# A change to a kernel

A Trainium2 kernel in Tile for eight cores. Each change is traced through the code before it is run; then its result is given, and at the end why.

## The inputs

From the reference program:

~~~python
D_MODEL = 1024
BATCH = 1
SEQ = 1024
DEPTH = 2
N_MIXERS = 2
N_LRU_LAYERS = (DEPTH + 1) // 2
N_SB_LAYERS = DEPTH // 2
LRU_HEADS = max(4, D_MODEL // 64)
LRU_BLOCK = max(16, (((4 * D_MODEL) // 3) // LRU_HEADS) // 16 * 16)
LRU_WIDTH = LRU_HEADS * LRU_BLOCK
LRU_C = 8.0
CONV_WIDTH = 4
SB_HEAD_DIM = 64
SB_HEADS = max(4, D_MODEL // SB_HEAD_DIM)
SB_WIDTH = SB_HEADS * SB_HEAD_DIM
Q_BLOCK = 128
RMS_EPS = 1e-6
kernel_name = "hybrid_rglru_stickbreaking_trunk"
_drawn_inputs = setup_float32
def setup_float32(seed: int = 0) -> dict:
    key = jax.random.key(0)
    ks = jax.random.split(key, 12)
    f32 = jnp.float32
    x = jax.random.normal(ks[0], (BATCH, SEQ, D_MODEL), f32)
    norm_g = 1.0 + 0.02 * jax.random.normal(ks[1], (DEPTH, D_MODEL), f32)
    final_norm_g = 1.0 + 0.02 * jax.random.normal(ks[2], (D_MODEL,), f32)
    lru_w_in = jax.random.normal(ks[3], (N_LRU_LAYERS, D_MODEL, 2 * LRU_WIDTH), f32) * D_MODEL ** -0.5
    lru_conv_w = jax.random.normal(ks[4], (N_LRU_LAYERS, CONV_WIDTH, LRU_WIDTH), f32) * CONV_WIDTH ** -0.5
    lru_conv_b = 0.01 * jax.random.normal(ks[5], (N_LRU_LAYERS, LRU_WIDTH), f32)
    lru_w_gates = jax.random.normal(ks[6], (N_LRU_LAYERS, LRU_HEADS, LRU_BLOCK, 2 * LRU_BLOCK), f32) * LRU_BLOCK ** -0.5
    lru_b_gates = 0.01 * jax.random.normal(ks[7], (N_LRU_LAYERS, LRU_HEADS, 2 * LRU_BLOCK), f32)
    u = jax.random.uniform(ks[8], (N_LRU_LAYERS, LRU_WIDTH), f32, minval=0.9, maxval=0.999)
    a0 = u ** (1.0 / LRU_C)
    lru_lambda = jnp.log(a0) - jnp.log1p(-a0)
    lru_w_out = jax.random.normal(ks[9], (N_LRU_LAYERS, LRU_WIDTH, D_MODEL), f32) * LRU_WIDTH ** -0.5
    sb_w_in = jax.random.normal(ks[10], (N_SB_LAYERS, D_MODEL, 4 * SB_WIDTH), f32) * D_MODEL ** -0.5
    sb_w_out = jax.random.normal(ks[11], (N_SB_LAYERS, SB_WIDTH, D_MODEL), f32) * SB_WIDTH ** -0.5
    return {"x": x, "norm_g": norm_g, "final_norm_g": final_norm_g,
            "lru_w_in": lru_w_in, "lru_conv_w": lru_conv_w, "lru_conv_b": lru_conv_b,
            "lru_w_gates": lru_w_gates, "lru_b_gates": lru_b_gates, "lru_lambda": lru_lambda,
            "lru_w_out": lru_w_out, "sb_w_in": sb_w_in, "sb_w_out": sb_w_out}
def setup_float32(seed=0):
    import zlib
    import numpy as np
    out = dict(_drawn_inputs(seed))
    spreads = {}
    factors = {'norm_g': 3.594, 'final_norm_g': 2.784, 'lru_b_gates': 8.0}
    for name, (base, spread) in spreads.items():
        noise = np.random.default_rng([zlib.crc32(name.encode()), seed]).standard_normal(out[name].shape)
        drawn = base * np.exp(spread * noise) if base else spread * noise
        out[name] = __import__('jax').numpy.asarray(drawn.astype(out[name].dtype))
    for name, factor in factors.items():
        out[name] = (out[name] * factor).astype(out[name].dtype)
    return out
def setup_inputs():
    return {k: jnp.asarray(v).astype(jnp.bfloat16) for k, v in setup_float32(0).items()}
~~~

## The kernel

This version passes the check below.

~~~python
from concourse import mybir
import concourse.bass as bass
from concourse.libnrt import (
    TRN2_NUM_CORES_PER_NODE,
    PhysicalAddress,
    get_dma_mask_from_physical,
    logical_to_physical_core_id,
)
BF = mybir.dt.bfloat16
F32 = mybir.dt.float32
AF = mybir.ActivationFunctionType
OP = mybir.AluOpType
GROUPS = [list(range(8))]
ALL = ("core_a", "core_b", "hbm")
EPS = 1e-6
BIG = 30000.0
def input_shard_spec():
    return {
        "lru_conv_w": (None, None, ALL),
        "lru_conv_b": (None, ALL),
        "lru_w_gates": (None, ALL, None, None),
        "lru_b_gates": (None, ALL, None),
        "lru_lambda": (None, ALL),
    }
def kernel(tc, ins, outs):
    nc = tc.nc
    V, S, G, T, SY = nc.vector, nc.scalar, nc.gpsimd, nc.tensor, nc.sync
    out = outs[0][0]
    x = ins["x"][0]
    from contextlib import ExitStack
    es = ExitStack()
    with es:
        wp = es.enter_context(tc.sbuf_pool(name="wp", bufs=1))
        wo1 = wp.tile([128, 10, 1024], BF, name="wo1")
        wo2 = wp.tile([128, 8, 1024], BF, name="wo2")
        sbw = wp.tile([128, 8, 512], BF, name="sbw")
        sbr = sbw
        h2T = [[wp.tile([128, 8, 2, 128], BF, name=f"h2T{f}{i}") for i in range(2)] for f in range(2)]
        rB = [wp.tile([128, 8, 65], F32, name=f"rB{f}") for f in range(2)]
        rbo = [wp.tile([128, 65], F32, name=f"rbo{f}") for f in range(2)]
        vr = [wp.tile([128, 4], F32, name=f"vr{f}") for f in range(2)]
        x2b = [[wp.tile([128, 256], BF, name=f"x2b{f}{i}") for i in range(2)] for f in range(2)]
        h2o = [[wp.tile([128, 2, 128], BF, name=f"h2o{f}{i}") for i in range(2)] for f in range(2)]
        xown = wp.tile([128, 2, 512], BF, name="xown")
        x2 = [wp.tile([128, 512], F32, name=f"x2{f}") for f in range(2)]
        fg = wp.tile([128, 512], BF, name="fg")
        sel2 = wp.tile([128, 128], F32, name="sel2")
        yg = [wp.tile([80, 8, 2, 64], BF, name=f"yg{f}") for f in range(2)]
        og = [wp.tile([128, 8, 64], BF, name=f"og{c}") for c in range(2)]
        ob = [wp.tile([128, 512], BF, name=f"ob{c}") for c in range(2)]
        sq2 = wp.tile([128, 512], BF, name="sq2")
        ident = wp.tile([128, 128], BF, name="ident")
        identf = wp.tile([128, 128], F32, name="identf")
        negtri = wp.tile([128, 128], BF, name="negtri")
        selw = wp.tile([128, 255], BF, name="selw")
        ygr = [wp.tile([128, 5, 2, 64], BF, name=f"ygr{f}") for f in range(2)]
        ogr = [wp.tile([128, 8, 64], BF, name=f"ogr{c}") for c in range(2)]
        kA = wp.tile([128, 2, 1024], BF, name="kA")
        qA = wp.tile([128, 2, 1024], BF, name="qA")
        mhalf = wp.tile([128, 8], F32, name="mhalf")
        stat2 = wp.tile([128, 8], F32, name="stat2")
        prm = wp.tile([128, 28], F32, name="prm")
        prmb = wp.tile([128, 28], BF, name="prmb")
        lru = ExitStack()
        lp = lru.enter_context(tc.sbuf_pool(name="lp", bufs=1))
        psm = lru.enter_context(tc.psum_pool(name="psm", bufs=5))
        pst = lru.enter_context(tc.psum_pool(name="pst", bufs=3))
        xs = [lp.tile([128, 1024], BF, name=f"x{i}") for i in range(8)]
        xT = [lp.tile([128, 8, 512], BF, name=f"xT{i}") for i in range(2)]
        wir = [lp.tile([128, 8, 160], BF, name=f"wir{i}") for i in range(2)]
        wx = lp.tile([128, 8, 2, 128], BF, name="wx")
        wc = lp.tile([128, 8, 128], BF, name="wc")
        rstdB = [lp.tile([128, 512], F32, name=f"rstdB{i}") for i in range(2)]
        xbs = [lp.tile([80, 1040], BF, name=f"xbs{i}") for i in range(2)]
        xc = [lp.tile([96, 1024], BF, name=f"xc{i}") for i in range(2)]
        wg = lp.tile([96, 2, 160], BF, name="wg")
        praw = [lp.tile([n, 128], BF, name=f"praw{i}") for i, n in enumerate((8, 2, 10, 8))]
        L = lp.tile([80, 2], F32, name="L")
        m4L = lp.tile([80, 2], F32, name="m4L")
        p2L = lp.tile([80, 2], F32, name="p2L")
        diag = lp.tile([80, 8, 80], BF, name="diag")
        ssq = [lp.tile([128, 4], F32, name=f"ssq{i}") for i in range(2)]
        rs = [lp.tile([128, 4], F32, name=f"rs{i}") for i in range(2)]
        thg = [lp.tile([80, 512], BF, name=f"thg{h}") for h in range(2)]
        junk = lp.tile([128, 512], BF, name="junk")
        sqj = lp.tile([128, 1024], BF, name="sqj")
        def quad(name, dt):
            return [[lp.tile([80, 512], dt, name=f"{name}{h}{f}") for f in range(2)] for h in range(2)]
        thr, thi, av = quad("thr", F32), quad("thi", BF), quad("av", F32)
        Wv = thr
        sg, p1, qq = quad("sg", BF), quad("p1", BF), quad("qq", BF)
        gs = [[lp.tile([96, 512], BF, name=f"gs{h}{f}") for f in range(2)] for h in range(2)]
        hh, sW = quad("hh", BF), quad("sW", BF)
        def warm(n):
            pw = psm.tile([128, 512], F32, name="pw", tag="m")
            for _ in range(n):
                T.matmul(pw[:], lhsT=junk[:, 0:128], rhs=junk[:], start=True, stop=True)
        ms = ExitStack()
        ms.enter_context(tc.manual_schedule())
        V.memset(ident[:], 1.0)
        V.memset(praw[1][:], 0.0)
        V.memset(praw[2][:], 0.0)
        V.memset(junk[:], 0.0)
        S.dma_start(out=praw[1][0:2, 0:80], in_=ins["lru_lambda"][0].rearrange("(h p) -> h p", p=80))
        S.activation(L[:], junk[0:80, 0:2], AF.Softplus)
        for i in range(4):
            SY.dma_start(out=xs[i][:], in_=x[128 * i:128 * i + 128, :])
        SY.dma_start(out=praw[0][:], in_=ins["norm_g"][0].rearrange("(k p) -> k p", p=128))
        SY.dma_start(out=praw[2][0:8, 0:80], in_=ins["lru_conv_w"][0].rearrange("k (h p) -> (k h) p", p=80))
        SY.dma_start(out=praw[2][8:10, 0:80], in_=ins["lru_conv_b"][0].rearrange("(h p) -> h p", p=80))
        pid = G.partition_id()
        G.affine_select(out=ident[:], in_=ident[:], pattern=[[1, 128]], base=0, channel_multiplier=-1,
                        compare_op=OP.is_equal, fill=0.0)
        def load_wi(p):
            G.dma_start(out=wir[p][:, :, 0:160], in_=ins["lru_w_in"][0][:, bass.ds(pid * 160 + 1280 * p, 160)].rearrange("(k p) c -> p k c", p=128))
        load_wi(0)
        load_wi(1)
        G.memset(mhalf[:], -0.5)
        G.memset(xc[0][64:96], 1.0)
        G.memset(xc[1][64:96], 1.0)
        V.memset(wx[:, :, :, 80:96], 0.0)
        def selects():
            G.memset(negtri[:], -1.0)
            G.affine_select(out=negtri[:], in_=negtri[:], pattern=[[-1, 128]], base=0, channel_multiplier=1,
                            compare_op=OP.is_gt, fill=0.0)
            for h in range(2):
                rows = slice(64 - 64 * h, 96 - 64 * h)
                G.memset(kA[rows, h], -1.0)
                G.affine_select(out=kA[rows, h].rearrange("p (j s) -> p j s", s=128),
                                in_=kA[rows, h].rearrange("p (j s) -> p j s", s=128),
                                pattern=[[-1, 8], [0, 128]], base=0, channel_multiplier=1,
                                compare_op=OP.is_gt, fill=0.0)
        def load_sbw(w):
            G.dma_start(out=sbr[:, :, 128 * w:128 * w + 128],
                        in_=ins["sb_w_in"][0][:, bass.ds(pid * 128 + 1024 * w, 128)].rearrange("(k p) c -> p k c", p=128))
        V.tensor_copy(identf[:], ident[:])
        V.tensor_copy(sel2[:], ident[:])
        V.tensor_copy(sel2[0:64, 64:128], ident[0:64, 0:64])
        V.tensor_copy(sel2[64:128, 0:64], ident[64:128, 64:128])
        V.memset(xbs[0][:, 0:3], 0.0)
        V.memset(xbs[1][:, 0:3], 0.0)
        warm(5)
        def rsqrt(dst, src, n):
            V.tensor_scalar(out=src, in0=src, scalar1=1.0 / 1024.0, scalar2=EPS, op0=OP.mult, op1=OP.add)
            G.tensor_tensor(out=dst, in0=src, in1=mhalf[:, 0:n], op=OP.pow)
        def SQ(i):
            S.activation(sqj[:], xs[i][:], AF.Square, accum_out=ssq[i // 4][:, i % 4:i % 4 + 1])
        def TR(i):
            pt = pst.tile([128, 8, 128], BF, name="pt")
            for k in range(8):
                T.transpose(pt[:, k], xs[i][:, 128 * k:128 * k + 128], ident[:])
            V.tensor_copy(xT[i // 4][:, :, 128 * (i % 4):128 * (i % 4) + 128], pt[:])
        def BC(hf):
            pb = psm.tile([128, 512], F32, name="pb", tag="m")
            for i in range(4):
                T.matmul(pb[:, 128 * i:128 * i + 128], lhsT=rs[hf][:, i:i + 1].to_broadcast([128, 128]),
                         rhs=identf[:], start=True, stop=True)
            V.tensor_copy(rstdB[hf][:], pb[:])
        lhs = {(0, 0): lambda k: wx[:, k, 0, 0:80], (0, 1): lambda k: wx[:, k, 0, 0:112], (1, 0): lambda k: wx[:, k, 1],
               (1, 1): lambda k: wx[:, k, 1, 0:112], (2, 0): lambda k: wc[:, k], (2, 1): lambda k: wc[:, k]}
        rows = {(0, 0): 80, (0, 1): 112, (1, 0): 128, (1, 1): 112, (2, 0): 128, (2, 1): 128}
        def inproj(w, hf, bc=None, ps=None, ks=range(8)):
            if ps is None:
                ps = psm.tile([128, 512], F32, name="ps", tag="m")
            for k in ks:
                T.matmul(ps[0:rows[w, hf]], lhsT=lhs[w, hf](k), rhs=xT[hf][:, k], start=(k == 0), stop=(k == 7))
                if bc is not None and k == 5:
                    BC(bc)
            return ps
        def XBE(ps, h, f):
            V.tensor_tensor(out=xbs[h][:, 3 + 512 * f:3 + 512 * f + 512], in0=ps[0:80], in1=rstdB[f][0:80], op=OP.mult)
        def GX(ps, f, h):
            V.tensor_tensor(out=gs[h][f][64:80], in0=ps[96:112], in1=rstdB[f][96:112], op=OP.mult)
        pcs = {}
        def CONV(h, f, bias=True):
            pc = psm.tile([80, 512], F32, name="pc", tag="m")
            for k in range(4):
                T.matmul(pc[:], lhsT=diag[:, 2 * k + h], rhs=xbs[h][:, 512 * f + k:512 * f + k + 512], start=(k == 0), stop=(k == 3))
            pcs[h, f] = pc
            if bias:
                BIAS(h, f)
        def BIAS(h, f):
            pc = pcs[h, f]
            V.tensor_scalar(out=xc[h][0:80, 512 * f:512 * f + 512], in0=pc[:], scalar1=prm[0:80, 18 + h:19 + h], scalar2=None, op0=OP.add)
        def GATES(h, f):
            t = slice(512 * f, 512 * f + 512)
            pr = psm.tile([80, 512], F32, name="pr", tag="m")
            T.matmul(pr[:], lhsT=wg[0:81, h, 0:80], rhs=xc[h][0:81, t], start=True, stop=True)
            pi = psm.tile([80, 512], F32, name="pi", tag="m")
            T.matmul(pi[:], lhsT=wg[0:81, h, 80:160], rhs=xc[h][0:81, t], start=True, stop=True)
            S.activation(thr[h][f][:], pr[:], AF.Tanh, scale=0.5)
            S.activation(thi[h][f][:], pi[:], AF.Tanh, scale=0.5)
            S.activation(av[h][f][:], thr[h][f][:], AF.Exp, scale=m4L[:, h:h + 1], bias=m4L[:, h:h + 1])
            S.activation(Wv[h][f][:], thr[h][f][:], AF.Tanh, scale=p2L[:, h:h + 1], bias=p2L[:, h:h + 1])
        def P1(h, f):
            t = slice(512 * f, 512 * f + 512)
            G.tensor_scalar(out=thi[h][f][:], in0=thi[h][f][:], scalar1=1.0, scalar2=1.0, op0=OP.mult, op1=OP.add)
            G.tensor_tensor(out=p1[h][f][:], in0=thi[h][f][:], in1=xc[h][0:80, t], op=OP.mult)
        def SQRT(h, f):
            S.activation(sW[h][f][:], Wv[h][f][:], AF.Sqrt, scale=0.25)
        def QQ(h, f):
            V.scalar_tensor_tensor(out=qq[h][f][:], in0=av[h][f][:], scalar=1.0, in1=p1[h][f][:], op0=OP.add, op1=OP.mult)
        def SCAN(h, f):
            V.tensor_tensor(out=qq[h][f][:], in0=sW[h][f][:], in1=qq[h][f][:], op=OP.mult)
            V.tensor_tensor_scan(out=hh[h][f][:], data0=av[h][f][:], data1=qq[h][f][:],
                                 initial=(0.0 if f == 0 else hh[h][0][:, 511:512]), op0=OP.mult, op1=OP.add)
        def GE(pg, h, f):
            r = slice(64 * h, 64 * h + 64)
            V.tensor_tensor(out=gs[h][f][0:64], in0=pg[r], in1=rstdB[f][r], op=OP.mult)
        def TG(h, f):
            if f == 0:
                S.activation(thg[h][:], gs[h][f][0:80], AF.Tanh, scale=0.5)
                G.tensor_scalar(out=thg[h][:], in0=thg[h][:], scalar1=0.5, scalar2=0.5, op0=OP.mult, op1=OP.add)
                G.tensor_tensor(out=sg[h][f][:], in0=thg[h][:], in1=gs[h][f][0:80], op=OP.mult)
            else:
                S.activation(sg[h][f][:], gs[h][f][0:80], AF.Silu)
        def YG(h, f):
            V.tensor_tensor(out=yg[f][:, :, h], in0=hh[h][f][:].rearrange("p (s t) -> p s t", t=64),
                            in1=sg[h][f][:].rearrange("p (s t) -> p s t", t=64), op=OP.mult)
        def foldsb(k):
            V.tensor_scalar(out=sbw[:, k], in0=sbr[:, k], scalar1=prm[:, 20 + k:21 + k], scalar2=None, op0=OP.mult)
        def fold(ks):
            for k in ks:
                V.tensor_scalar(out=wx[:, k, :, 0:80], in0=wir[0][:, k].rearrange("p (h c) -> p h c", h=2), scalar1=prm[:, k:k + 1],
                                scalar2=None, op0=OP.mult)
        def foldg():
            w4 = wir[1][:].rearrange("p k (h c) -> p k h c", h=2)
            for h in range(2):
                V.tensor_tensor(out=wx[:, :, 1 - h, 96:112], in0=w4[:, :, h, 64:80],
                                in1=prmb[:, 0:8].unsqueeze(2).to_broadcast([128, 8, 16]), op=OP.mult)
            V.tensor_copy(wx[:, :, 1, 112:128], wx[:, :, 0, 96:112])
        def foldc():
            w4 = wir[1][:].rearrange("p k (h c) -> p k h c", h=2)
            for k in range(8):
                G.tensor_scalar(out=wc[:, k].rearrange("p (h c) -> p h c", h=2), in0=w4[:, k, :, 0:64], scalar1=prm[:, k:k + 1],
                                scalar2=1.0, op0=OP.mult, op1=OP.mult)
        def small(i, n, lo):
            pp = psm.tile([128, n], BF, name="pp", tag="m")
            T.transpose(pp[:], praw[i][:], ident[0:n, 0:n])
            V.tensor_copy(prm[:, lo:lo + n], pp[:])
            V.tensor_copy(prmb[:, lo:lo + n], pp[:])
        for i in range(4):
            SQ(i)
            if i == 0:
                for m in range(4, 8):
                    SY.dma_start(out=xs[m][:], in_=x[128 * m:128 * m + 128, :])
                SY.dma_start(out=praw[3][:], in_=ins["norm_g"][1].rearrange("(k p) -> k p", p=128))
                SY.dma_start(out=wg[0:80], in_=ins["lru_w_gates"][0].rearrange("h i o -> i h o"))
                SY.dma_start(out=wg[80:81], in_=ins["lru_b_gates"][0].unsqueeze(0))
                for R in range(8):
                    SY.dma_start(out=wo1[16 * R:16 * R + 16],
                                 in_=ins["lru_w_out"][0][R * 160:R * 160 + 160].rearrange("(b a) d -> a b d", a=16))
            TR(i)
            if i == 0:
                small(1, 2, 8)
                S.activation(L[:], prm[0:80, 8:10], AF.Softplus, scale=-1.0)
        small(0, 8, 0)
        warm(1)
        fold(range(5))
        rsqrt(rs[0][:], ssq[0][:], 4)
        fold(range(5, 8))
        for i in range(4, 8):
            SQ(i)
        xh = x.rearrange("(f s) c -> s f c", f=2)
        for n in range(2):
            G.dma_start(out=xown[64 * n:64 * n + 64], in_=xh[bass.ds(pid * 64, 64), :, 512 * n:512 * n + 512])
        for n in range(2):
            SY.dma_start(out=fg[64 * n:64 * n + 64], in_=ins["final_norm_g"][512 * n:512 * n + 512].unsqueeze(0).to_broadcast([64, 512]))
        V.tensor_scalar(out=m4L[:], in0=L[:], scalar1=-4.0, scalar2=None, op0=OP.mult)
        V.tensor_scalar(out=p2L[:], in0=L[:], scalar1=2.0, scalar2=None, op0=OP.mult)
        x00 = inproj(0, 0)
        foldc()
        small(2, 10, 10)
        foldg()
        V.tensor_tensor(out=diag[:], in0=ident[0:80, 0:80].unsqueeze(1).to_broadcast([80, 8, 80]),
                        in1=prmb[0:80, 10:18].unsqueeze(2).to_broadcast([80, 8, 80]), op=OP.mult)
        BC(0)
        XBE(x00, 0, 0)
        x10 = inproj(1, 0)
        CONV(0, 0, False)
        XBE(x10, 1, 0)
        BIAS(0, 0)
        CONV(1, 0)
        load_sbw(0)
        load_sbw(1)
        rsqrt(rs[1][:], ssq[1][:], 4)
        GATES(0, 0)
        P1(0, 0)
        load_sbw(3)
        V.tensor_tensor(out=gs[0][0][64:96], in0=x10[96:128], in1=rstdB[0][96:128], op=OP.mult)
        TR(4)
        GATES(1, 0)
        P1(1, 0)
        gd = psm.tile([128, 512], F32, name="gd", tag="m")
        T.matmul(gd[0:16], lhsT=ident[64:96, 80:96], rhs=gs[0][0][64:96], start=True, stop=True)
        g0 = inproj(2, 0)
        V.tensor_copy(gs[1][0][64:80], gd[0:16])
        TR(5)
        BC(1)
        GE(g0, 0, 0)
        GE(g0, 1, 0)
        TR(6)
        TG(0, 0)
        TG(1, 0)
        TR(7)
        small(3, 8, 20)
        load_sbw(2)
        QQ(0, 0)
        SQRT(0, 0)
        SQRT(1, 0)
        x01 = inproj(0, 1)
        QQ(1, 0)
        SCAN(0, 0)
        YG(0, 0)
        SCAN(1, 0)
        YG(1, 0)
        XBE(x01, 0, 1)
        x11 = inproj(1, 1)
        GX(x01, 1, 1)
        XBE(x11, 1, 1)
        CONV(0, 1)
        GX(x11, 1, 0)
        g1 = inproj(2, 1)
        GATES(0, 1)
        with tc.collective(replica_groups=GROUPS, sems=8,
                           shared_outs=[t[:] for t in (*ygr, *h2T[0], *h2T[1], *rB)]) as cc:
            sA, sH, sR = cc.sems[0:2], cc.sems[2:6], cc.sems[6:8]
            def a2a1(f):
                n = cc.remote_dma_broadcast_einops(ygr[f][:], yg[f][:], remote_sem=sA[f],
                                                   rearrange="R (b a) S h t -> S (R a) b h t", sizes={"a": 16})
                cc.wait_inc(sA[f], n, acquire=[ygr[f][:]])
            def omm(f, i, po):
                for j in range(10):
                    for n in range(2):
                        T.matmul(po[64 * n:64 * n + 64], lhsT=ygr[f][:, j % 5, j // 5],
                                 rhs=wo1[:, j, 512 * n + 256 * i:512 * n + 256 * i + 256], start=(j == 0), stop=(j == 9))
                V.tensor_tensor(out=x2b[f][i][:], in0=po[:], in1=xown[:, f, 256 * i:256 * i + 256], op=OP.add)
            na = {}
            def otr(f, i, pt, eng=S):
                for k in range(2):
                    T.transpose(pt[:, k], x2b[f][i][:, 128 * k:128 * k + 128], ident[:])
                (S.copy if eng is S else V.tensor_copy)(h2o[f][i][:], pt[:])
                na[f, i] = cc.remote_dma_broadcast_einops(h2T[f][i][:], h2o[f][i][:], remote_sem=sH[2 * f + i],
                                                          repeat="R p k t -> S p R k t")
            def ostat(f, po):
                for i in range(2):
                    t = slice(256 * i, 256 * i + 256)
                    V.tensor_tensor(out=x2[f][:, t], in0=po[i][:], in1=xown[:, f, t], op=OP.add)
            def osq(f):
                S.activation(sq2[:], x2[f][:], AF.Square, accum_out=stat2[:, f:f + 1])
            def orstd(f, p1_):
                T.matmul(p1_, lhsT=sel2[:], rhs=stat2[:, f:f + 1], start=True, stop=True)
                V.tensor_scalar(out=stat2[:, f:f + 1], in0=p1_, scalar1=1.0 / 1024.0, scalar2=EPS, op0=OP.mult, op1=OP.add)
                G.tensor_tensor(out=rbo[f][:, 64:65], in0=stat2[:, f:f + 1], in1=mhalf[:, 0:1], op=OP.pow)
            def orB(f, p2_):
                T.matmul(p2_, lhsT=rbo[f][0:64, 64:65].to_broadcast([64, 128]), rhs=identf[0:64, 0:64], start=True, stop=True)
                V.tensor_copy(rbo[f][:, 0:64], p2_)
                n = cc.remote_dma_broadcast_einops(rB[f][:], rbo[f][:], remote_sem=sR[f], repeat="R p t -> S p R t")
                cc.wait_inc(sR[f], n, acquire=[rB[f][:]])
            def hwait(f, i):
                cc.wait_inc(sH[2 * f + i], na[f, i], acquire=[h2T[f][i][:]])
            a2a1(0)
            selects()
            P1(0, 1)
            for k in (0, 1, 4, 5):
                foldsb(k)
            po0 = [psm.tile([128, 256], F32, name="po", tag="m") for _ in range(2)]
            omm(0, 0, po0[0])
            omm(0, 1, po0[1])
            otr(0, 0, pst.tile([128, 2, 128], BF, name="pt2", tag="pt"), V)
            otr(0, 1, pst.tile([128, 2, 128], BF, name="pt2", tag="pt"), V)
            ostat(0, po0)
            osq(0)
            CONV(1, 1)
            pb = psm.tile([128, 512], F32, name="pb0", tag="m")
            orstd(0, pb[:, 0:1])
            GATES(1, 1)
            pb = psm.tile([128, 512], F32, name="pb0", tag="m")
            orB(0, pb[:, 0:64])
            GE(g1, 0, 1)
            GE(g1, 1, 1)
            for k in (2, 3, 6, 7):
                foldsb(k)
            P1(1, 1)
            QQ(0, 1)
            SQRT(0, 1)
            SQRT(1, 1)
            QQ(1, 1)
            TG(0, 1)
            TG(1, 1)
            SCAN(0, 1)
            SCAN(1, 1)
            YG(0, 1)
            YG(1, 1)
            a2a1(1)
            lru.close()
            ap = es.enter_context(tc.sbuf_pool(name="ap", bufs=1))
            ar = es.enter_context(tc.sbuf_pool(name="ar", bufs=6))
            ph = ExitStack()
            pa = es.enter_context(tc.psum_pool(name="pa", bufs=2))
            pz = es.enter_context(tc.psum_pool(name="pz", bufs=2))
            pm = ph.enter_context(tc.psum_pool(name="pm", bufs=2))
            qP = ap.tile([128, 1024], BF, name="qP")
            kP = ap.tile([128, 1024], BF, name="kP")
            vT = ap.tile([128, 8, 128], BF, name="vT")
            sgt = ap.tile([128, 1024], BF, name="sgt")
            gt = ap.tile([128, 1024], BF, name="gt")
            tg = ap.tile([128, 1024], BF, name="tg")
            x3 = [ap.tile([128, 512], F32, name=f"x3{c}") for c in range(2)]
            sr = ap.tile([128, 4], F32, name="sr")
            epst = ap.tile([128, 1], F32, name="epst")
            oall = wo1[:].rearrange("p j d -> p (j d)")[:, 0:7168].rearrange("p (c r d) -> p c r d", c=2, r=7)
            V.memset(epst[:], EPS)
            def proj(w, c, i, ps):
                for k in range(2):
                    for n in range(2):
                        T.matmul(ps[:], lhsT=sbw[:, 4 * n + 2 * i + k, 128 * w:128 * w + 128], rhs=h2T[c][i][:, :, k, 64 * n:64 * n + 64],
                                 start=(i == 0 and k == 0 and n == 0), stop=(i == 1 and k == 1 and n == 1))
                return ps
            def rBc(c):
                return rB[c][:, :, 0:64]
            def c4(ap_):
                return ap_.rearrange("p (r t) -> p r t", t=64)
            def evq(ps, c):
                V.scalar_tensor_tensor(out=c4(qP[:, 512 * c:512 * c + 512]), in0=c4(ps[:]), scalar=0.125, in1=rBc(c), op0=OP.mult, op1=OP.mult)
            def evk(ps, c):
                V.tensor_tensor(out=c4(kP[:, 512 * c:512 * c + 512]), in0=c4(ps[:]), in1=rBc(c), op=OP.mult)
            def evg(ps, c):
                V.tensor_tensor(out=c4(gt[:, 512 * c:512 * c + 512]), in0=c4(ps[:]), in1=rBc(c), op=OP.mult)
            def pad(c):
                for h in range(2):
                    r = slice(64 * h, 64 * h + 64)
                    t = slice(512 * c, 512 * c + 512)
                    V.tensor_copy(qA[r, h, t], qP[r, t])
                    V.tensor_copy(kA[r, h, t], kP[r, t])
            blist = [(c, j) for c in range(2) for j in range(4 * c + 4)]
            blocks = {}
            def geom(c, j):
                lo = max(128 * j, 512 * c)
                return lo, 512 * (c + 1) - lo
            def phase1(c, j):
                lo, w = geom(c, j)
                z = pz.tile([128, 2, 512], F32, name="z", tag="z")
                for h in range(2):
                    r = slice(64 * h, 64 * h + 64)
                    T.matmul(z[:, h, 0:w], lhsT=kP[r, 128 * j:128 * j + 128], rhs=qP[r, lo:lo + w], start=True, stop=True)
                spf = ap.tile([128, 2, w], F32, name=f"spf{c}_{j}")
                sp = ap.tile([128, 2, w], BF, name=f"sp{c}_{j}")
                S.activation(spf[:], z[:, :, 0:w], AF.Softplus)
                if 128 * j >= 512 * c:
                    G.affine_select(out=sp[:, :, 0:128], in_=spf[:, :, 0:128], pattern=[[0, 2], [1, 128]], base=0,
                                    channel_multiplier=-1, compare_op=OP.is_gt, fill=0.0)
                    G.affine_select(out=spf[:, :, 0:128], in_=spf[:, :, 0:128], pattern=[[0, 2], [1, 128]], base=0,
                                    channel_multiplier=-1, compare_op=OP.is_gt, fill=BIG)
                else:
                    G.tensor_copy(sp[:], spf[:])
                blocks[c, j] = (spf, sp)
            def sp1(c, j):
                lo, w = geom(c, j)
                spf, sp = blocks[c, j]
                if 128 * j >= 512 * c and w > 128:
                    V.tensor_copy(sp[:, :, 128:w], spf[:, :, 128:w])
            pR = {}
            def rsum(c):
                pR = pa.tile([128, 512], F32, name="pR", tag="av")
                m = 2 * c + 2
                for j in range(m):
                    for g in range(2):
                        for h in range(2):
                            o = 64 - 64 * h + 32 * g
                            i = j + m * g
                            lo, w = geom(c, i)
                            T.matmul(pR[o:o + 32, 512 - w:512], lhsT=selw[:, 127 - i:159 - i], rhs=blocks[c, i][1][:, h],
                                     start=(j == 0), stop=(j == m - 1))
                for h in range(2):
                    o = 64 - 64 * h
                    if c == 0:
                        V.tensor_copy(qA[o:o + 32, h, 0:256], pR[o:o + 32, 0:256])
                        V.tensor_copy(qA[o:o + 64, h, 256:512], pR[o:o + 64, 256:512])
                    else:
                        V.tensor_copy(qA[o:o + 64, h, 512:1024], pR[o:o + 64])
            pv = {}
            def vproj(j):
                c = j // 4
                if j % 4 == 0:
                    pv[c] = pa.tile([128, 4, 128], F32, name="pv", tag="av")
                m = 0
                for i in range(2):
                    for k in range(2):
                        for n in range(2):
                            for o in range(2):
                                T.matmul(pv[c][64 * o:64 * o + 64, j % 4], lhsT=h2T[c][i][:, 2 * (j % 4) + o, k, 64 * n:64 * n + 64],
                                         rhs=sbw[:, 4 * n + 2 * i + k, 256:384], start=(m == 0), stop=(m == 7))
                            m += 1
            def vev(c):
                V.tensor_copy(vr[c][0:64], rB[c][0:64, 0::2, 64])
                V.tensor_copy(vr[c][64:128], rB[c][64:128, 1::2, 64])
                V.tensor_tensor(out=vT[:, 4 * c:4 * c + 4], in0=pv[c][:], in1=vr[c][:].unsqueeze(2).to_broadcast([128, 4, 128]), op=OP.mult)
            hwait(0, 0)
            hwait(0, 1)
            q0 = pm.tile([128, 512], F32, name="pq", tag="mm")
            k0 = pm.tile([128, 512], F32, name="pq", tag="mm")
            g0 = pa.tile([128, 512], F32, name="pg", tag="av")
            for i in range(2):
                for w, ps in ((0, q0), (1, k0), (3, g0)):
                    proj(w, 0, i, ps)
            evq(q0, 0)
            evk(k0, 0)
            evg(g0, 0)
            V.memset(qA[:], 0.0)
            for j in range(4):
                vproj(j)
            phase1(0, 0)
            phase1(0, 1)
            po1 = [pm.tile([128, 512], F32, name="po1", tag="mm")[:, 0:256] for i in range(2)]
            omm(1, 0, po1[0])
            omm(1, 1, po1[1])
            vev(0)
            zt = pa.tile([128, 2, 512], BF, name="pt1", tag="av")
            for i in range(2):
                otr(1, i, zt[:, i, 0:256].rearrange("p (k t) -> p k t", k=2), V)
            ostat(1, po1)
            osq(1)
            sp1(0, 0)
            sp1(0, 1)
            phase1(0, 2)
            phase1(0, 3)
            pad(0)
            V.memset(selw[:], 0.0)
            V.memset(selw[:, 127:128], 1.0)
            pb = pa.tile([128, 512], F32, name="pb1", tag="av")
            orstd(1, pb[:, 0:1])
            sp1(0, 2)
            hwait(1, 0)
            hwait(1, 1)
            q1 = pm.tile([128, 512], F32, name="pq", tag="mm")
            k1 = pm.tile([128, 512], F32, name="pq", tag="mm")
            proj(0, 1, 0, q1)
            proj(1, 1, 0, k1)
            orB(1, pb[:, 64:128])
            sp1(0, 3)
            for h in range(2):
                o = 64 - 64 * h
                V.tensor_copy(kA[o + 32:o + 64, h], kA[o:o + 32, h])
            G.dma_start(out=wo2[:], in_=ins["sb_w_out"][0].rearrange("(k p) d -> p k d", p=128))
        with tc.collective(replica_groups=GROUPS, sems=5, shared_outs=[*(t[:] for t in ogr), oall]) as cc:
            sO, sF = cc.sems[0:2], cc.sems[2:5]
            proj(0, 1, 1, q1)
            proj(1, 1, 1, k1)
            evq(q1, 1)
            evk(k1, 1)
            for j in range(4, 8):
                vproj(j)
            rsum(0)
            phase1(1, 0)
            phase1(1, 1)
            vev(1)
            g1 = pa.tile([128, 512], F32, name="pg", tag="av")
            for i in range(2):
                proj(3, 1, i, g1)
                for j in range(2 * i + 2, 2 * i + 4):
                    phase1(1, j)
            evg(g1, 1)
            pad(1)
            for j in range(4, 8):
                phase1(1, j)
                sp1(1, j)
            pav, zs = {}, []
            def scores(c, j):
                lo, w = geom(c, j)
                spf, sp = blocks[c, j]
                z = (pz, pz, pz3)[len(zs) % 3].tile([128, 2, 512], F32, name="z2", tag="z")
                zs.append(z)
                for h in range(2):
                    T.matmul(z[:, h, 0:w], lhsT=kA[:, h, 128 * j:128 * j + 128], rhs=qA[:, h, lo:lo + w], start=True, stop=False)
                    T.matmul(z[:, h, 0:w], lhsT=negtri[:], rhs=sp[:, h], start=False, stop=True)
                V.tensor_tensor(out=spf[:], in0=z[:, :, 0:w], in1=spf[:], op=OP.subtract)
                att = ar.tile([128, 2, 512], BF, name="att")
                S.activation(att[:, :, 0:w], spf[:], AF.Exp)
                blocks[c, j] = att
            def av_(c, j):
                lo, w = geom(c, j)
                if c not in pav:
                    pav[c] = pa.tile([128, 512], F32, name="pav", tag="av")
                for h in range(2):
                    T.matmul(pav[c][64 * h:64 * h + 64, 512 - w:512], lhsT=vT[:, j, 64 * h:64 * h + 64], rhs=blocks[c, j][:, h, 0:w],
                             start=(j == 0), stop=(j == 4 * c + 3))
            def ogout(c):
                t = slice(512 * c, 512 * c + 512)
                V.tensor_tensor(out=og[c][:].rearrange("p s t -> p (s t)"), in0=pav[c][:], in1=sgt[:, t], op=OP.mult)
                n = cc.remote_dma_broadcast_einops(ogr[c][:], og[c][:], remote_sem=sO[c], rearrange="R p S t -> S p R t")
                cc.wait_inc(sO[c], n, acquire=[ogr[c][:]])
            def gate(c):
                t = slice(512 * c, 512 * c + 512)
                S.activation(tg[:, t], gt[:, t], AF.Tanh, scale=0.5)
                G.tensor_scalar(out=tg[:, t], in0=tg[:, t], scalar1=0.5, scalar2=0.5, op0=OP.mult, op1=OP.add)
                G.tensor_tensor(out=sgt[:, t], in0=tg[:, t], in1=gt[:, t], op=OP.mult)
            ph.close()
            pz3 = es.enter_context(tc.psum_pool(name="pz3", bufs=1))
            order = [(0, j) for j in range(4)] + [(1, j) for j in range(8)]
            def S_(*idx):
                for i in idx:
                    scores(*order[i])
            def A_(*idx):
                for i in idx:
                    av_(*order[i])
            gate(0)
            S_(0, 1)
            rsum(1)
            S_(2)
            gate(1)
            S_(3)
            A_(0)
            S_(4, 5)
            A_(1, 2)
            S_(6, 7)
            A_(3, 4)
            ogout(0)
            S_(8, 9)
            A_(5, 6)
            S_(10, 11)
            A_(7, 8, 9, 10, 11)
            ogout(1)
            def o2mm(c, po, lo, w):
                for R in range(8):
                    for n in range(2):
                        T.matmul(po[64 * n:64 * n + 64], lhsT=ogr[c][:, R], rhs=wo2[:, R, 512 * n + lo:512 * n + lo + w],
                                 start=(R == 0), stop=(R == 7))
                t = slice(lo, lo + w)
                V.tensor_tensor(out=x3[c][:, t], in0=po, in1=x2[c][:, t], op=OP.add)
            def arms(m, sends, waited):
                for arm in tc.SwitchCoreId([mybir.EngineType.Pool], n=TRN2_NUM_CORES_PER_NODE):
                    rank = arm.logical % 8
                    first = arm.logical - rank
                    phys = [logical_to_physical_core_id(first + r, arm.node_id_4, trn_type="TRN2") for r in range(8)]
                    masks = [get_dma_mask_from_physical(p, phys[0]) for p in phys]
                    if rank == 0:
                        if m == 0:
                            cc.wait_entry_barrier(synchronizes=[oall])
                        c, lo, w = waited
                        cc.wait_inc(sF[m], sum(bin(k).count("1") for k in masks[1:]), acquire=[oall[:, c, :, lo:lo + w]])
                    else:
                        pa_ = PhysicalAddress.from_phys(phys[0], node_id=arm.node_id_4)
                        for sem, c, lo, w in sends:
                            cc.remote_dma(oall[:, c, rank - 1, lo:lo + w], ob[c][:, lo:lo + w], remote_sem=sF[sem],
                                          pid=pa_.pnc, routing_id=pa_.rid, dma_engine_mask=masks[rank])
            def store(c, lo, w):
                for n in range(2):
                    d = slice(512 * n + lo, 512 * n + lo + w)
                    SY.dma_start(out=out[512 * c + 64:512 * c + 512, d].rearrange("(r t) d -> t r d", t=64),
                                 in_=oall[64 * n:64 * n + 64, c, :, lo:lo + w])
            def own(c):
                for n in range(2):
                    SY.dma_start(out=out[512 * c:512 * c + 64, 512 * n:512 * n + 512], in_=ob[c][64 * n:64 * n + 64])
            po = pa.tile([128, 512], F32, name="po2", tag="av")
            o2mm(0, po[:], 0, 512)
            S.activation(sr[:, 2:3], epst[:], AF.Sqrt)
            S.activation(sq2[:], x3[0][:], AF.Square, accum_out=stat2[:, 4:5])
            pb = pz3.tile([128, 2, 512], F32, name="pb3", tag="z")
            T.matmul(pb[:, 0, 0:1], lhsT=sel2[:], rhs=stat2[:, 4:5], start=True, stop=True)
            S.activation(sr[:, 0:1], pb[:, 0, 0:1], AF.Sqrt, bias=epst[:], scale=1.0 / 1024.0)
            V.reciprocal(sr[:, 1:2], sr[:, 0:1])
            V.scalar_tensor_tensor(out=ob[0][:], in0=x3[0][:], scalar=sr[:, 1:2], in1=fg[:], op0=OP.mult, op1=OP.mult)
            for i in range(2):
                t = slice(256 * i, 256 * i + 256)
                po = pz.tile([128, 2, 512], F32, name="po3", tag="z")
                o2mm(1, po[:, 0, 0:256], 256 * i, 256)
                S.activation(sq2[:, t], x3[1][:, t], AF.Square, accum_out=stat2[:, 5 + i:6 + i])
            V.tensor_tensor(out=x3[1][:, 0:256], in0=x3[1][:, 0:256], in1=fg[:, 0:256], op=OP.mult)
            for i in range(2):
                T.matmul(pb[:, 1, 0:1], lhsT=sel2[:], rhs=stat2[:, 5 + i:6 + i], start=(i == 0), stop=(i == 1))
            S.activation(sr[:, 2:3], pb[:, 1, 0:1], AF.Sqrt, bias=epst[:], scale=1.0 / 1024.0)
            V.reciprocal(sr[:, 3:4], sr[:, 2:3])
            V.tensor_scalar(out=ob[1][:, 0:256], in0=x3[1][:, 0:256], scalar1=sr[:, 3:4], scalar2=None, op0=OP.mult)
            V.scalar_tensor_tensor(out=ob[1][:, 256:512], in0=x3[1][:, 256:512], scalar=sr[:, 3:4], in1=fg[:, 256:512], op0=OP.mult, op1=OP.mult)
            arms(0, [(0, 0, 0, 512)], (0, 0, 512))
            arms(1, [(1, 1, 0, 256), (2, 1, 256, 256)], (1, 0, 256))
            arms(2, [], (1, 256, 256))
        own(0)
        own(1)
        store(0, 0, 512)
        store(1, 0, 256)
        store(1, 256, 256)
        ms.close()
~~~

## The check

Each version is built for the chip and then run in the instruction-level simulator with its race detector on. The run must end, and the outputs must be finite and agree with the reference within bounds. A version can fail by a data race, a semaphore race, a deadlock, NaN or inf, wrong values, a read of memory that it has not written, or a refusal by the build. The simulator fills memory that was never written with NaN and refuses most reads of bytes that still belong to an earlier tile. Tile gives a tile its slot at its first write; tiles of one tag take their slots in the order in which the code first writes them, while other ready work may be reordered; a deadlock over slots is found when the kernel is built.

## Change 1, to the kernel above

~~~diff
--- before.py
+++ after.py
@@ -109,6 +109,7 @@
         SY.dma_start(out=praw[2][0:8, 0:80], in_=ins["lru_conv_w"][0].rearrange("k (h p) -> (k h) p", p=80))
         SY.dma_start(out=praw[2][8:10, 0:80], in_=ins["lru_conv_b"][0].rearrange("(h p) -> h p", p=80))
         pid = G.partition_id()
+        pids = SY.partition_id()
         G.affine_select(out=ident[:], in_=ident[:], pattern=[[1, 128]], base=0, channel_multiplier=-1,
                         compare_op=OP.is_equal, fill=0.0)
         def load_wi(p):
@@ -182,7 +183,7 @@
         def BIAS(h, f):
             pc = pcs[h, f]
             V.tensor_scalar(out=xc[h][0:80, 512 * f:512 * f + 512], in0=pc[:], scalar1=prm[0:80, 18 + h:19 + h], scalar2=None, op0=OP.add)
-        def GATES(h, f):
+        def GATES(h, f, mid=None):
             t = slice(512 * f, 512 * f + 512)
             pr = psm.tile([80, 512], F32, name="pr", tag="m")
             T.matmul(pr[:], lhsT=wg[0:81, h, 0:80], rhs=xc[h][0:81, t], start=True, stop=True)
@@ -190,6 +191,8 @@
             T.matmul(pi[:], lhsT=wg[0:81, h, 80:160], rhs=xc[h][0:81, t], start=True, stop=True)
             S.activation(thr[h][f][:], pr[:], AF.Tanh, scale=0.5)
             S.activation(thi[h][f][:], pi[:], AF.Tanh, scale=0.5)
+            if mid:
+                mid()
             S.activation(av[h][f][:], thr[h][f][:], AF.Exp, scale=m4L[:, h:h + 1], bias=m4L[:, h:h + 1])
             S.activation(Wv[h][f][:], thr[h][f][:], AF.Tanh, scale=p2L[:, h:h + 1], bias=p2L[:, h:h + 1])
         def P1(h, f):
@@ -364,21 +367,20 @@
             P1(0, 1)
             for k in (0, 1, 4, 5):
                 foldsb(k)
+            GE(g1, 0, 1)
+            GE(g1, 1, 1)
+            CONV(1, 1)
             po0 = [psm.tile([128, 256], F32, name="po", tag="m") for _ in range(2)]
             omm(0, 0, po0[0])
             omm(0, 1, po0[1])
+            GATES(1, 1, lambda: osq(0))
             otr(0, 0, pst.tile([128, 2, 128], BF, name="pt2", tag="pt"), V)
             otr(0, 1, pst.tile([128, 2, 128], BF, name="pt2", tag="pt"), V)
             ostat(0, po0)
-            osq(0)
-            CONV(1, 1)
             pb = psm.tile([128, 512], F32, name="pb0", tag="m")
             orstd(0, pb[:, 0:1])
-            GATES(1, 1)
             pb = psm.tile([128, 512], F32, name="pb0", tag="m")
             orB(0, pb[:, 0:64])
-            GE(g1, 0, 1)
-            GE(g1, 1, 1)
             for k in (2, 3, 6, 7):
                 foldsb(k)
             P1(1, 1)
@@ -515,12 +517,12 @@
             po1 = [pm.tile([128, 512], F32, name="po1", tag="mm")[:, 0:256] for i in range(2)]
             omm(1, 0, po1[0])
             omm(1, 1, po1[1])
-            vev(0)
             zt = pa.tile([128, 2, 512], BF, name="pt1", tag="av")
             for i in range(2):
                 otr(1, i, zt[:, i, 0:256].rearrange("p (k t) -> p k t", k=2), V)
             ostat(1, po1)
             osq(1)
+            vev(0)
             sp1(0, 0)
             sp1(0, 1)
             phase1(0, 2)
@@ -551,10 +553,9 @@
             evk(k1, 1)
             for j in range(4, 8):
                 vproj(j)
-            rsum(0)
+            vev(1)
             phase1(1, 0)
             phase1(1, 1)
-            vev(1)
             g1 = pa.tile([128, 512], F32, name="pg", tag="av")
             for i in range(2):
                 proj(3, 1, i, g1)
@@ -562,7 +563,10 @@
                     phase1(1, j)
             evg(g1, 1)
             pad(1)
-            for j in range(4, 8):
+            rsum(0)
+            sp1(1, 4)
+            sp1(1, 5)
+            for j in range(6, 8):
                 phase1(1, j)
                 sp1(1, j)
             pav, zs = {}, []
@@ -676,9 +680,10 @@
             arms(0, [(0, 0, 0, 512)], (0, 0, 512))
             arms(1, [(1, 1, 0, 256), (2, 1, 256, 256)], (1, 0, 256))
             arms(2, [], (1, 256, 256))
-        own(0)
-        own(1)
-        store(0, 0, 512)
-        store(1, 0, 256)
-        store(1, 256, 256)
+        with tc.If(pids == 0):
+            own(0)
+            store(0, 0, 512)
+            own(1)
+            store(1, 0, 256)
+            store(1, 256, 256)
         ms.close()
~~~

### Trace

1. The diff, hunk by hunk.
   - `pids = SY.partition_id()`: a core index held for the sync engine.
   - `GATES(h, f, mid=None)`: an optional callback between the two gate Tanh activations and the Exp that writes `av`.
   - Gate and out-projection section: `GE(g1, 0, 1)`, `GE(g1, 1, 1)` and `CONV(1, 1)` move ahead of `po0`. `GATES(1, 1, lambda: osq(0))` moves ahead of `otr` and `ostat(0, po0)`. It touches psm tag "m" (5 slots), pst (3 slots), `x2[0]`, `stat2`, `sq2`.
   - `vev(0)` moves behind `osq(1)`: pa tag "av" (2 slots), `vr[0]`, `vT`.
   - `rsum(0)` moves behind `pad(1)`, and `vev(1)` moves up: pa tag "av", `qA`.
   - The phase1 loop now runs over 6 and 7 only, with `sp1(1, 4)` and `sp1(1, 5)` written out.
   - The output stores go under `tc.If(pids == 0)`, reordered.

2. `pids` and the If. The stores are `SY.dma_start`, and `pids` is produced on SY, so the condition is on the engine that issues the stores. The gather arm sends to `phys[0]`, the core with `rank == 0`, and only that arm waits on `sF[m]` with `acquire=[oall[...]]`. Does any core other than 0 hold output that must be stored? `oall` is filled by ranks 1 to 7 into rank 0, with index `rank - 1` from 0 to 6, and `own` stores rank 0's 64 rows. Row coverage for c=0 is 0..63 by `own(0)` and 64..511 by `store(0, 0, 512)`; for c=1 it is 512..575 and 576..1023 in two column halves per n. Rank 0 alone covers all 1024 rows, so skipping the other cores drops nothing there.

3. Callers of `GATES` with no callback: `GATES(0, 0)`, `GATES(1, 0)` and `GATES(0, 1)` leave `mid` as None, and `if mid:` skips. Their instruction streams are as before.

4. Early `GE(g1, ...)`. It reads `g1[0:64]` and `g1[64:128]`, written by `g1 = inproj(2, 1)`, and `rstdB[1]`, written by `BC(1)`. It writes `gs[h][1][0:64]`; rows 64..79 come from `GX(x01, 1, 1)` and `GX(x11, 1, 0)`. `TG` still comes after both. The name `g1` is rebound only later, in the projection section. All reads have earlier writers.

5. Early `CONV(1, 1)`. It reads `xbs[1]` columns 512 to 1026. Column 512..514 come from `XBE(x10, 1, 0)` and 515..1026 from `XBE(x11, 1, 1)`, both earlier. `BIAS` writes `xc[1][0:80, 512:1024]`, which `GATES(1, 1)` reads with the ones row at partition 80. That closes the operand side.

6. Slots of tag "m" here. In order of first write: g1, pr and pi of `GATES(0, 1)`, pc(1,1), po0[0], po0[1], pr, pi, pb0, pb0. When pr and pi of `GATES(1, 1)` are first written, the two po0 tiles are live until `ostat`, g1 has been freed by `GE`, and pc by `BIAS`. That is 2 held plus 2 wanted out of 5. The two pb0 tiles come after `ostat` frees po0. Whether slots are taken in rotation or from a free list, none waits on a later instruction.

7. The callback itself. `osq(0)` is `S.activation(sq2[:], x2[f][:], AF.Square, accum_out=stat2[:, f:f + 1])` with f = 0. Who writes `x2[0]` before this read? The code as traced now runs:
   - `omm(0, 0, po0[0])` and `omm(0, 1, po0[1])`, whose vector instruction writes `x2b[f][i]`, a bf16 tile of another name;
   - `GATES(1, 1, lambda: osq(0))`, where `mid()` is called at once, after the `thi` activation;
   - `otr(0, 0, ...)` and `otr(0, 1, ...)`, which read `x2b` and write `h2o`;
   - `ostat(0, po0)`, which writes `x2[f][:, t]` for t = 0:256 and then 256:512.

8. Is the lambda deferred so that it emits its instruction later? No. It is a plain Python call made inside `GATES` between two `S.activation` lines, and `GATES` returns before `ostat` is called. The Square is therefore recorded ahead of both writes. Dependencies follow that order, so the later `ostat` writes are ordered behind the read, and the read gets no wait on them.

9. Could an earlier line have filled `x2[0]`? It is created by `x2 = [wp.tile([128, 512], F32, name=f"x2{f}") for f in range(2)]`. Searching for writers of `x2`: the only one is the `out=x2[f][:, t]` in `ostat`. No memset covers it, and `ostat(0, ...)` is called once. The tile also gets its slot only at its first write, which is that `ostat`. All 512 columns of the Square's input are thus unwritten on every core, on every schedule. If such a read were let through, NaN would enter `stat2[:, 0:1]`, then `orstd(0)`, `rbo[0]`, `rB[0]`, and everything scaled by it.

10. `vev(0)` later. The pa tiles in order are g0, pv[0], pt1, pb1. pt1 takes the slot that `evg(g0, 0)` frees, and pv[0] keeps the other until `vev(0)`. pb1 comes after `vev(0)`, with pt1 already copied out by `otr`. vT's first four blocks are read only by `av_`, much later. Nothing cycles.

11. `vev(1)` earlier and `rsum(0)` later. pv[1] is freed at `vev(1)`, then pg, then pR after `evg(g1, 1)`. At most two are live. `rsum(0)` writes `qA` in columns 0..511, on rows 64..127 of h=0 and 0..63 of h=1. `pad(1)` writes columns 512..1023. These are disjoint, and the first `scores(0, 0)` is behind both.

12. phase1 coverage for c=1. Direct calls give j=0 and 1; the g1 loop with `range(2 * i + 2, 2 * i + 4)` gives 2, 3 and then 4, 5; the last loop gives 6, 7. All eight blocks exist, where the old loop had redone 4 and 5. `sp1` for 4, 5, 6 fills columns 128:w (w = 512, 384, 256), and for 7 w is 128, so it is empty. The count is right.

13. Weighing. The slots, the block count, the moved evacuations and the guarded stores all close on the code. The fault is the Square of `x2[0]` recorded before `ostat(0, po0)`, the only writer of those bytes. It is certain and is met in the first collective section, before any NaN could reach an output. The forecast is a refused or flagged read of memory never written.

Verdict before the run: it reads memory that it has not written, or goes out of bounds (chance of passing: 3 in 100).

### Result

The version read memory that it had not written, or went out of bounds.

~~~text
concourse.bass_interp.WorkerFailure: Worker process crashed during simulation: 1 (exit code 1), 2 (exit code 1), 3 (exit code 1), 4 (exit code 1), 5 (exit code 1), 6 (exit code 1), 7 (exit code 1), 8 (exit code 1)
Worker 1 raised RuntimeError: Attempt to read data for sbuf tensor x20_119 (id: 28) accessed memory that's uninitialized
(The other workers' errors are in this exception's `raised`, and on stderr.)
~~~

## Trying a fix

Step 7 found it: the message's `x20_119` is `x2[0]`, read by `osq(0)` through the new callback in `GATES(1, 1, lambda: osq(0))`, ahead of `ostat(0, po0)`. A repair has to record both `ostat` writes before that call; moving `ostat` keeps the callback.

~~~diff
--- before.py
+++ after.py
@@ -374,8 +374,8 @@
             omm(0, 0, po0[0])
             omm(0, 1, po0[1])
+            ostat(0, po0)
             GATES(1, 1, lambda: osq(0))
             otr(0, 0, pst.tile([128, 2, 128], BF, name="pt2", tag="pt"), V)
             otr(0, 1, pst.tile([128, 2, 128], BF, name="pt2", tag="pt"), V)
-            ostat(0, po0)
             pb = psm.tile([128, 512], F32, name="pb0", tag="m")
             orstd(0, pb[:, 0:1])
~~~

`ostat(0, po0)` needs only the finished `po0` tiles and `xown`, and its two writes fill all 512 columns before the Square. Both `po0` slots of tag "m" are now released by instructions recorded ahead of `pr` and `pi`, so no slot cycle appears. What remains is whatever the early stop hid: the moved `vev` and `rsum` calls and the stores under `tc.If(pids == 0)` have not yet run. A pass is likely. Chance of passing: 85 in 100.

The patched version passed the check.

The run met no second fault in the simulator; the patched version was not run on a chip. The patch cures the fault: the Square now follows both of its writes. It gives up the place of `ostat(0, po0)` behind the `GATES` call and the two `otr` calls, and keeps the callback. No second place needs mending, since `osq(1)` already follows `ostat(1, po1)`. No moved hunk was tested alone.

## Why change 1 failed

The check requires that memory be written before an activation such as this Square reads it. Tile takes the order of a read and a write of the same bytes from the order in which the code records them. Before the change, `ostat(0, po0)` stood directly before `osq(0)`, so the read depended on both writes.

A chip would be harmed too (not run). By the code, the Square would sum whatever bytes lay there into `stat2[:, 0:1]`, which feeds `orstd(0)`, `rbo[0]` and the `rB[0]` sent to every core.

The trace in hindsight. The forecast was right, and steps 7 to 9 decided it: the immediate callback, then the search that found `ostat` as sole writer.

Two side remarks are false.
- Step 2: "only that arm waits on `sF[m]`". By default `cc.wait_inc` executes nothing; the later reads of `oall`, here the stores, wait for the announced count.
- Step 11: `rsum(0)` "writes `qA` in columns 0..511, on rows 64..127 of h=0 and 0..63 of h=1". For columns 0..255 only `qA[o:o + 32, ...]` is written, rows 64..95 and 0..31. The full 64 rows hold for 256..511. The disjointness from `pad(1)` still stands.

The patched version's pass settles in the simulator the doubts on block coverage and the guarded stores.

To carry over. When an emitter is passed as a callback into another helper, find where the helper calls it and check that every tile it reads has its writer called before that point.
